# A change to a kernel

A Trainium2 kernel in Tile for eight cores. Each change is traced through the code before it is run; then its result is given, and at the end why.

## The inputs

From the reference program:

~~~python
D_MODEL = 1024
BATCH = 1
SEQ = 256
DEPTH = 2
N_MIXERS = 2
HEAD_DIM = 64
N_HEADS = D_MODEL // HEAD_DIM
ATTN_WIDTH = N_HEADS * HEAD_DIM
ROPE_THETA = 10000.0
NORM_EPS = 1e-6
NSA_KV_HEADS = 2
NSA_GROUP = N_HEADS // NSA_KV_HEADS
NSA_KV_WIDTH = NSA_KV_HEADS * HEAD_DIM
NSA_BRANCHES = 3
CMP_LEN = 32
CMP_STRIDE = 16
CMP_HIDDEN = 256
SLC_LEN = 64
SLC_TOP = 16
WIN_LEN = 512
NSA_IN = ATTN_WIDTH + 6 * NSA_KV_WIDTH + ATTN_WIDTH + NSA_BRANCHES * N_HEADS
SLC_Q_BLOCK = 32
WIN_Q_BLOCK = 128
DIL_PATTERNS = ((128, 1), (512, 4), (2048, 16))
DIL_GROUP_HEADS = (N_HEADS - 2 * (N_HEADS // 3), N_HEADS // 3, N_HEADS // 3)
DIL_IN = 4 * ATTN_WIDTH
DIL_Q_BLOCK = 32
kernel_name = "hybrid_nsa_dilated_adaln_trunk"
_drawn_inputs = setup_float32
def setup_float32(seed: int = 0) -> dict:
    key = jax.random.key(0)
    ks = jax.random.split(key, 16)
    n_a = len(range(0, DEPTH, N_MIXERS))
    n_b = len(range(1, DEPTH, N_MIXERS))
    D = D_MODEL
    def nrm(k, shape, s):
        return jax.random.normal(k, shape, jnp.float32) * s
    return {
        "x": nrm(ks[0], (BATCH, SEQ, D), 1.0),
        "c": nrm(ks[1], (BATCH, D), 1.0),
        "norm_g": 1.0 + nrm(ks[2], (DEPTH, D), 0.05),
        "ada_w": nrm(ks[3], (DEPTH, D, 3 * D), 0.5 * D ** -0.5),
        "ada_b": nrm(ks[4], (DEPTH, 3 * D), 0.02),
        "nsa_w_in": nrm(ks[5], (n_a, D, NSA_IN), D ** -0.5),
        "nsa_pe_k": nrm(ks[6], (n_a, CMP_LEN, HEAD_DIM), 0.1),
        "nsa_pe_v": nrm(ks[7], (n_a, CMP_LEN, HEAD_DIM), 0.1),
        "nsa_ck_w1": nrm(ks[8], (n_a, CMP_LEN * HEAD_DIM, CMP_HIDDEN), (CMP_LEN * HEAD_DIM) ** -0.5),
        "nsa_ck_w2": nrm(ks[9], (n_a, CMP_HIDDEN, HEAD_DIM), CMP_HIDDEN ** -0.5),
        "nsa_cv_w1": nrm(ks[10], (n_a, CMP_LEN * HEAD_DIM, CMP_HIDDEN), (CMP_LEN * HEAD_DIM) ** -0.5),
        "nsa_cv_w2": nrm(ks[11], (n_a, CMP_HIDDEN, HEAD_DIM), CMP_HIDDEN ** -0.5),
        "nsa_w_out": nrm(ks[12], (n_a, ATTN_WIDTH, D), ATTN_WIDTH ** -0.5),
        "dil_w_in": nrm(ks[13], (n_b, D, DIL_IN), D ** -0.5),
        "dil_w_out": nrm(ks[14], (n_b, ATTN_WIDTH, D), ATTN_WIDTH ** -0.5),
        "final_g": 1.0 + nrm(ks[15], (D,), 0.05),
    }
def setup_float32(seed=0):
    import zlib
    import numpy as np
    out = dict(_drawn_inputs(seed))
    spreads = {}
    factors = {'norm_g': 5.12,
     'ada_b': 4.402,
     'nsa_pe_k': 8.0,
     'nsa_pe_v': 8.0,
     'nsa_ck_w1': 4.085,
     'nsa_ck_w2': 4.026}
    for name, (base, spread) in spreads.items():
        noise = np.random.default_rng([zlib.crc32(name.encode()), seed]).standard_normal(out[name].shape)
        drawn = base * np.exp(spread * noise) if base else spread * noise
        out[name] = jnp.asarray(drawn.astype(out[name].dtype))
    for name, factor in factors.items():
        out[name] = (out[name] * factor).astype(out[name].dtype)
    return out
def setup_inputs():
    return {k: jnp.asarray(v).astype(jnp.bfloat16) for k, v in setup_float32(0).items()}
~~~

## The kernel

This version passes the check below. Parts that the changes do not touch are left out, as marked.

~~~python
import numpy as np
import ml_dtypes
import concourse.bass as bass
from concourse import mybir
BF = mybir.dt.bfloat16
FH = mybir.dt.float16
F32 = mybir.dt.float32
FR = mybir.dt.float32r
ACT = mybir.ActivationFunctionType
ALU = mybir.AluOpType
AX = mybir.AxisListType
GROUPS = [list(range(8))]
BIG = -1.0e30
ALL8 = ("core_a", "core_b", "hbm")
IN4 = ("core_b", "hbm")
def input_shard_spec():
    return {
        "ada_w": (None, None, ALL8),
        "ada_b": (None, ALL8),
        "nsa_ck_w1": (None, IN4, None),
        "nsa_cv_w1": (None, IN4, None),
        "nsa_pe_k": (None, IN4, None),
        "nsa_pe_v": (None, IN4, None),
    }
def _bf(a):
    return np.ascontiguousarray(np.asarray(a, np.float32).astype(ml_dtypes.bfloat16))
def _consts():
# ... lines 28 to 30 left out
    inv = 10000.0 ** (-np.arange(half, dtype=np.float64) / half)
    ang = np.arange(256)[None, :] * inv[:, None]
    bm = (p[:, None] % 32 == p[None, :] % 32).astype(np.float32) / 1024.0
    q = p[:, None]
    k = p[None, :]
    caus = np.where(k <= q, 0.0, BIG)
    causT = caus.T
    cmpm = np.zeros((128, 2, 2, 15), np.float32)
    for t in range(2):
        ok = (16 * np.arange(15) + 31)[None, :] <= (t * 128 + p)[:, None]
        cmpm[:, 0, t] = np.where(ok, 0.0, BIG)
        cmpm[:, 1, t] = ok[:, 0:1]
# ... lines 43 to 49 left out
    f32c = cmpm.reshape(128, 60).astype(np.float32)
    selb = np.zeros((8, 2, 128), np.float32)
    for b in range(2):
        for m in range(128):
            selb[2 * (m // 32) + b, b, m] = 1.0
    smalls = np.zeros((6, 1024), np.float32)
    for i in range(4):
# ... lines 57 to 68 left out
    for core in range(8):
        for h in range(2):
            win, dil = pat[grp[2 * core + h]]
            d = np.arange(256)[:, None] - np.arange(256)[None, :]
            m = np.where((d >= 0) & (d <= win) & (d % dil == 0), 0.0, BIG)
            masks[core, :, h] = np.concatenate([m[:128, :128], m[128:, :128], m[128:, 128:]], 1)
    return dict(
        f32c=f32c,
        csc=_bf(csc),
        bfc=_bf(np.concatenate([ident, caus, causT, bm], 1)),
        selb=selb.reshape(8, 256),
        smalls=_bf(smalls),
        repj=repj,
        corec=_bf(masks.reshape(8, 128, 768)),
    )
def kernel(tc, ins, outs):
    nc = tc.nc
    V, S, P, T, SP = nc.vector, nc.scalar, nc.gpsimd, nc.tensor, nc.sync
    dr = {k: nc.inline_tensor(v, name="c_" + k) for k, v in _consts().items()}
    with tc.sbuf_pool(name="sb", bufs=1) as sb, tc.psum_pool(name="ps", bufs=8) as ps, tc.manual_schedule():
        def tl(name, shape, dt=F32):
            return sb.tile(shape, dt, name=name)
        def bank(name, shape, dt=F32):
            return ps.tile(shape, dt, name=name, tag="bank")
        def hold(dst, src):
            V.tensor_copy(dst, src)
# ... lines 95 to 97 left out
        def open_hub(outs_):
            hub.outs = outs_
            hub.cm = tc.collective(replica_groups=GROUPS, shared_outs=outs_, sems=len(outs_))
            hub.cc = hub.cm.__enter__()
            hub.n = 0
        def send(dst, src, **kw):
            k = hub.n
            hub.n += 1
            inc = hub.cc.remote_dma_broadcast_einops(dst, src, remote_sem=hub.cc.sems[k], **kw)
            return k, inc, dst
        def recv(tok):
            k, inc, dst = tok
            hub.cc.wait_inc(hub.cc.sems[k], inc, acquire=[dst])
        AGP = dict(repeat="R p f -> S p R f")
        A2A = dict(rearrange="R p S f -> S p R f")
        def mm(out, lhsT, rhs, start, stop, **kw):
            T.matmul(out, lhsT, rhs, start=start, stop=stop, skip_group_check=True, **kw)
# ... lines 115 to 130 left out
        smalls = tl("smalls", [128, 1024], BF)
        selb = tl("selb", [8, 2, 128])
        rcn = tl("rcn", [32, 144])
        repj = tl("repj", [32, 128], FR)
        cn = rcn[:, 128:144]
        wo0 = tl("wo0", [128, 8, 128], BF)
# ... lines 137 to 142 left out
        S.dma_start(out=rowc[:], in_=ins["c"][0].rearrange("(c p) -> c p", p=128))
        S.dma_start(out=bfc[:, 0:128], in_=dr["bfc"][:, 0:128])
        def load_ada(l, h0, h1):
            for hh in range(h0, h1):
                SP.dma_start(out=ada[:, l, 2 * hh:2 * hh + 2, :],
                             in_=ins["ada_w"][l, 256 * hh:256 * hh + 256, :].rearrange("(c p) n -> p c n", p=128))
        def cols(off, n):
            return w_in[:, bass.ds(off, n)].rearrange("(c p) n -> p c n", p=128)
# ... lines 151 to 173 left out
        def loads_wz():
            SP.dma_start(out=f32c[:], in_=dr["f32c"][:, :])
            for i in range(2):
                SP.dma_start(out=wv[:, 4 * i:4 * i + 4, 134:262],
                             in_=cols(pid * 128 + 1792, 128)[:, 4 * i:4 * i + 4, :])
        wdl = ins["dil_w_in"][0].rearrange("(c p) (k n) -> p c k n", p=128, k=4)
        def load_wd(ids):
            for i in ids:
                for c in range(0, 8, 4):
                    SP.dma_start(out=wd[:, c:c + 4, i, :], in_=wdl[:, c:c + 4, i, bass.ds(pid * 128, 128)])
        wsrc = ins["nsa_w_out"][0].rearrange("(c p) n -> p c n", p=128)
        def load_wo0(i):
            SP.dma_start(out=wo0[:, 4 * i:4 * i + 4, :], in_=wsrc[:, 4 * i:4 * i + 4, bass.ds(pid * 128, 128)])
        def loads_w2():
            load_ada(1, 0, 4)
            load_wo0(0)
            load_wo0(1)
            SP.dma_start(out=smalls[0:6, :], in_=dr["smalls"][:, :])
            SP.dma_start(out=selb[:], in_=dr["selb"][:, :].rearrange("p (a b) -> p a b", a=2))
            load_wd((1,))
        def loads_w3():
            load_wd((2,))
            SP.dma_start(out=corec[:], in_=dr["corec"][bass.ds(pid, 1), :, :].rearrange("a p n -> (a p) n"))
            load_wd((3,))
            SP.dma_start(out=rcn[:], in_=dr["repj"][:, :])
            src = ins["dil_w_out"][0].rearrange("(c p) n -> p c n", p=128)
            for c in range(8):
                SP.dma_start(out=wo1[:, c, :], in_=src[:, c, :])
            for j in range(4):
                SP.dma_start(out=fgb[32 * j:32 * j + 32, :],
                             in_=ins["final_g"][256 * j:256 * j + 256].unsqueeze(0).to_broadcast([32, 256]))
# ... lines 205 to 218 left out
        xr = tl("xr", [128, 8, 32])
        ozr1 = tl("ozr1", [128, 8, 32], FH)
        ozs1 = tl("ozs1", [128, 8, 64], FH)
        evo = tl("evo", [128, 8, 256], BF)
        open_hub([modall[0][:], evp[:], modall[1][:], ozr[:, 0], ozr[:, 1], evh[:, 0], evh[:, 1], evs[:],
                  xr[:], ozs1[:], ozr1[:], evo[0:32], evo[32:64], evo[64:96], evo[96:128]])
        fz = tl("fz", [128, 512], BF)
        V.memset(fz[:], 0.0)
        nfill = [0]
        def fill(n, w=512):
            nfill[0] += 1
            f = bank("fill%d" % nfill[0], [128, 512])
            for _ in range(n):
                mm(f[:, 0:w], fz[:, 0:128], fz[:, 0:w], True, True)
# ... lines 233 to 249 left out
        V.memset(vaug[:, :, :, 64:65], 1.0)
        vaug1 = tl("vaug1", [128, 2, 2, 65], FH)
        V.memset(vaug1[:, :, :, 64:65], 1.0)
        onesh = tl("onesh", [128, 64], FH)
        V.memset(onesh[:], 1.0)
# ... lines 255 to 261 left out
        V.tensor_copy(e2h[:], e2b[:])
        oz5 = tl("oz5", [128, 2, 32], FH)
        V.memset(oz5[:], 0.0)
        nmT1 = tl("nmT1", [128, 256], BF)
        P.memset(smalls[:], 0.0)
        P.memset(nmT1[:], 0.0)
        idf = tl("idf", [128, 128])
        perm = tl("perm", [128, 128])
        pv4 = perm[:].rearrange("p (a b c) -> p a b c", a=2, b=2)
# ... lines 271 to 273 left out
        junk2 = tl("junk2", [128, 1024])
        fill(5)
        colps = bank("colps", [128, 32], BF)
        T.transpose(colps[:, 0:8], rowc[:, :], idb[0:8, 0:8])
# ... lines 278 to 286 left out
        V.tensor_copy(cols_sb[:, 0:8], colps[:, 0:8])
        S.activation(th[:], cT, ACT.Tanh, scale=0.5)
        for i in range(2):
            S.dma_start(out=wks[:, :, i, :], in_=cols((pidS // 4) * 64 + (1024 + 256 * (i + 1)), 64))
        V.scalar_tensor_tensor(junk2[:, 0:448], x_sb[:, 1, 576:1024], 1.0, x_sb[:, 1, 576:1024], ALU.mult, ALU.mult,
                               accum_out=ss[:, 2:3])
        V.scalar_tensor_tensor(sc32[:], th[:], 1.0, cT, ALU.add, ALU.mult)
        V.tensor_add(ss[:, 1:2], ss[:, 1:2], ss[:, 2:3])
        V.tensor_scalar(sc[:, :, 0], sc32[:], 0.5, None, ALU.mult)
        ms = tl("ms", [128, 2])
        V.tensor_scalar(ms[:], ss[:, 0:2], 1.0 / 1024.0, 1e-6, ALU.mult, ALU.add)
        V.scalar_tensor_tensor(sc[:, :, 1], sc32[:], 0.5, sc[:, :, 0], ALU.mult, ALU.subtract)
        rstd = tl("rstd", [128, 2])
        P.tensor_tensor(rstd[:], ms[:], nhalf[:], ALU.pow)
        P.tensor_copy(idf[:], idb)
        P.tensor_copy(wkc[0:1, 0, 0, 0:1], idf[0:1, 0:1])
        for b in range(2):
            P.tensor_copy(pv4[:, :, b, :], iv4[:, :, 1 - b, :])
        idfr = tl("idfr", [128, 128], FR)
        idh = tl("idh", [128, 128], FH)
        V.tensor_copy(idh[:], idb)
        A = [tl("A0", [128, 8]), tl("A1", [128, 8])]
        fl = [m[:].rearrange("p r j -> p (r j)") for m in modall]
        m3 = [tl("m30", [128, 3]), tl("m31", [128, 3])]
        def mod_mm(l, c0=0, c1=8, mp=None):
            if mp is None:
                mp = bank("mp%d" % l, [128, 3, 2])
                for j in range(3):
                    mm(mp[:, j, 0:1], rowb[:], idb[0:6, 3 * l + j:3 * l + j + 1], j == 0, False)
            for c in range(c0, c1):
                for j in range(3):
                    mm(mp[:, j, :], ada[:, l, c, 128 * j:128 * j + 128], sc[:, c, :], False, c == 7)
            return mp
        def mod_sum(l, mp):
            V.tensor_reduce(m3[l][:], mp[:], axis=AX.X, op=ALU.add)
        def mod_ag(l):
            recv(send(modall[l][:], m3[l][:], **AGP))
        def mod_a(l):
            V.scalar_tensor_tensor(A[l][:], fl[l][:, 8:16], 1.0, gT[:, l, :], ALU.add, ALU.mult)
        fill(2)
        xo = bank("xo", [128, 256])
        for t in range(2):
# ... lines 329 to 331 left out
        for t in range(2):
            V.tensor_scalar(dg[:, t, 0, :], idb, rstd[:, t:t + 1], None, ALU.mult)
        mp0 = mod_mm(0)
        V.scalar_tensor_tensor(dg[:, 0, 1, :], idb, rstd[:, 0:1], dg[:, 0, 0, :], ALU.mult, ALU.subtract)
# ... lines 336 to 341 left out
        hhi = tl("hhi", [128, 8, 256], FH)
        hf = tl("hf", [128, 8, 256], FR)
        wkcf = tl("wkcf", [128, 8, 128], FR)
        wksf = tl("wksf", [128, 8, 128], FR)
        wqf = tl("wqf", [128, 8, 128], FR)
        for i in range(4):
            P.tensor_copy(wksf[:, 2 * i:2 * i + 2], wks[:, 2 * i:2 * i + 2].rearrange("p c a b -> p c (a b)"))
# ... lines 349 to 361 left out
        for c in order:
            if (c // 2) % 2:
                V.tensor_scalar(hf[:, c, :], xhs[c], A[0][:, c:c + 1], fl[0][:, c:c + 1], ALU.mult, ALU.add)
            else:
                S.activation(hf[:, c, :], xhs[c], ACT.Identity, bias=fl[0][:, c:c + 1], scale=A[0][:, c:c + 1])
        S.activation(cs_sb[:], cs_ps[:], ACT.Copy)
        pkc = bank("pkc", [128, 256])
        pks = bank("pks", [128, 256])
        pq = bank("pq", [128, 256])
        def cseq(o):
            return (order[0], order[-1]) if o is pks else (0, 7)
        def proj(o, w, c):
            mm(o[:], w[:, c, :], hf[:, c, :], c == cseq(o)[0], c == cseq(o)[1])
# ... lines 375 to 378 left out
        x32 = tl("x32", [128, 2, 256])
        rr = tl("rr", [128, 2, 256], FR)
        ta = tl("ta", [128, 2, 256])
        tb = tl("tb", [128, 2, 256])
        kx = tl("kx", [128, 256], FR)
        sw = [bank("sw0", [128, 256]), bank("sw1", [128, 256])]
        for c in order:
            proj(pks, wksf, c)
        S.activation(x32[:, 0, :], pks[:], ACT.Copy)
        for i in range(2, 4):
            V.tensor_copy(wkcf[:, 2 * i:2 * i + 2], wkc[:, 2 * i:2 * i + 2].rearrange("p c a b -> p c (a b)"))
        for c in order[0:3]:
            V.tensor_copy(hhi[:, c, :], hf[:, c, :])
        S.activation(wqf[:, 4:6], wq[:, 4:6], ACT.Copy)
        V.tensor_copy(wqf[:, 6:8], wq[:, 6:8])
        for c in range(8):
            proj(pkc, wkcf, c)
        pet_ps = bank("pet_ps", [128, 8], BF)
        S.activation(kcs[:, 0, 0:232], pkc[:, bass.ds((pidS % 4) * 8, 232)], ACT.Copy)
        V.tensor_tensor(ta[:, 0, :], x32[:, 0, :], cosT, ALU.mult)
        V.tensor_tensor(kcs[:, 1, 0:232], pkc[:, bass.ds((pidV % 4) * 8, 232)], kcs[:, 0, 0:232], ALU.subtract)
        for c in order[3:6]:
            V.tensor_copy(hhi[:, c, :], hf[:, c, :])
        xres = tl("xres", [128, 256])
        S.activation(xres[:], xo[:], ACT.Copy)
        for c in range(8):
            proj(pq, wqf, c)
        mm(sw[0][:], perm[:], x32[:, 0, :], True, True)
        T.transpose(pet_ps[:], pe[:], idb[0:8, 0:8])
        S.activation(x32[:, 1, :], pq[:], ACT.Copy, scale=0.125)
        V.tensor_tensor(tb[:, 0, :], sw[0][:], sinT, ALU.mult)
        V.tensor_copy(kcs[:, 0, 240:248], pet_ps[:])
        P.tensor_tensor(rr[:, 0, :], ta[:, 0, :], tb[:, 0, :], ALU.add)
        q32 = x32[:, 1, :]
        qr = rr[:, 1, :]
# ... lines 414 to 416 left out
        def compress(kv, l0, l1):
            r0 = 64 * kv
            for l in range(l0, l1):
                for ch in range(2):
                    mm(pre_ps[kv][:, ch], w1[r0:r0 + 64, l, 128 * ch:128 * ch + 128], prev[r0:r0 + 64, :, 0:16, l],
                       l == 0 and ch == 0, l == 7)
        part = tl("part", [128, 2, 2, 15])
        peb = tl("peb", [128, 2, 2])
        def comp_red(kv):
            V.tensor_reduce(part[:, kv], pre_ps[kv][:, :, :, 0:15].rearrange("p c a n -> p c n a"),
                            axis=AX.X, op=ALU.add)
            V.tensor_copy(peb[:, kv, :], pre_ps[kv][:, :, 0, 15])
        def kk(h, b):
            return kr if h == b else kx[:]
# ... lines 431 to 433 left out
        PT = {(t, h): tl("PT%d%d" % (t, h), [128, 2, t + 1, 128], FH) for t in range(2) for h in range(2)}
        ptp = {}
        def s_max(t, h):
            nk = 128 * (t + 1)
            s = sps[t, h] = bank("s%d%d" % (t, h), [128, 2, 256])
            hs = slice(64 * h, 64 * h + 64)
            for b in (h, 1 - h):
                mm(s[:, b, 0:nk], qr[hs, 128 * t:128 * t + 128], kk(h, b)[hs, 0:nk], (b == h), False)
            for b in range(2):
                mm(s[:, b, 128 * t:128 * t + 128], idb, caus, False, True)
            V.tensor_reduce(negm[:, t, 2 * h:2 * h + 2], s[:, :, 0:nk], axis=AX.X, op=ALU.max, negate=True)
        def p_exp(t, h):
            for b in range(2):
                S.activation(Ps[t, h][:, b, :], sps[t, h][:, b, 0:128 * (t + 1)], ACT.Exp,
                             bias=negm[:, t, 2 * h + b:2 * h + b + 1])
        def p_T(t, h):
            ptp[t, h] = bank("pt%d%d" % (t, h), [128, 2, t + 1, 128], FH)
            for b in range(2):
                for kb in range(t + 1):
                    T.transpose(ptp[t, h][:, b, kb, :], Ps[t, h][:, b, 128 * kb:128 * kb + 128], idh[:])
        def p_cp(t, h, act):
            if act:
                S.activation(PT[t, h][:], ptp[t, h][:], ACT.Copy)
            else:
                V.tensor_copy(PT[t, h][:], ptp[t, h][:])
# ... lines 459 to 462 left out
        def v_mm(t):
            for c in range(8):
                mm(pv[:, t, :], hhi[:, c, 128 * t:128 * t + 128], wv[:, c, 0:134], c == 0, c == 7)
# ... lines 466 to 468 left out
        compress(1, 0, 8)
        S.activation(kx[0:64, :], rr[64:128, 0, :], ACT.Copy)
        S.activation(kx[64:128, :], rr[0:64, 0, :], ACT.Copy)
        fill(3)
        V.tensor_tensor(tb[:, 1, :], sw[1][:], sinT, ALU.mult)
        V.tensor_tensor(rr[:, 1, :], ta[:, 1, :], tb[:, 1, :], ALU.add)
        comp_red(0)
        comp_red(1)
        V.tensor_tensor(part[:], part[:], peb[:].unsqueeze(3).to_broadcast([128, 2, 2, 15]), ALU.add)
        tk_evp = send(evp[:], part[:].rearrange("p a b c -> p (a b c)"), **AGP)
        hold(f32c[0:1, 0:1], part[0:1, 0, 0, 0:1])
# ... lines 480 to 486 left out
        for t in range(2):
            P.tensor_scalar(dgr0[:, t, :], idf[:], rstd[:, t:t + 1], None, ALU.mult)
        inv0 = tl("inv0", [128, 2])
        V.scalar_tensor_tensor(inv0[:], ms[:], 32.0, rstd[:], ALU.mult, ALU.mult)
# ... lines 491 to 499 left out
        hidh = tl("hidh", [128, 2, 2, 2, 15], FH)
        V.tensor_reduce(pre[:], evp[:, bass.ds((pidV // 4) * 4, 4), :].rearrange("p r f -> p f r"), axis=AX.X, op=ALU.add)
        p_exp(1, 0)
        S.activation(pth[:], pre[:], ACT.Tanh, scale=0.5)
        s_max(1, 1)
        V.scalar_tensor_tensor(hid32[:], pth[:], 1.0, pre[:], ALU.add, ALU.mult)
        hv = hid32[:].rearrange("p (a b c) -> p a b c", a=2, b=2)
        V.scalar_tensor_tensor(hidh[:, 0].rearrange("p a b c -> p (a b c)"), pth[:], 1.0, pre[:], ALU.add, ALU.mult)
        P.tensor_tensor(hidh[:, 1], hv, hidh[:, 0], ALU.subtract)
        s_max(0, 1)
# ... lines 510 to 514 left out
        p_T(0, 0)
        p_cp(1, 0, False)
        kc_ps = bank("kc_ps", [128, 16])
        n = 0
# ... lines 519 to 527 left out
        for h in range(2):
            V.tensor_scalar(kbd[64 * h:64 * h + 64, h, :], kc_ps[64 * h:64 * h + 64, 0:15], 0.5, None, ALU.mult)
        P.tensor_copy(idfr[:], idf[:])
        cmb = tl("cmb", [128, 2, 2, 15], BF)
        P.tensor_copy(cmb[:], cmpm[:, 0].unsqueeze(2).to_broadcast([128, 2, 2, 15]))
        p_cp(0, 0, True)
        for h in range(2):
            V.tensor_scalar(vbd[32 * h:32 * h + 15, 64 * h:64 * h + 64], vc_ps[32 * h:32 * h + 15, :], 0.5, None,
                            ALU.mult)
        v_mm(1)
        sc_ps = bank("sc_ps", [128, 2, 2, 15])
        for t in range(2):
            mm(sc_ps[:, t].rearrange("p h n -> p (h n)"), q32[:, 128 * t:128 * t + 128],
               kbd[:].rearrange("p h n -> p (h n)"), t == 0, False)
        mm(sc_ps[:].rearrange("p t h n -> p (t h n)"), idb, cmb[:].rearrange("p t h n -> p (t h n)"), False, True)
        p_T(1, 1)
        p_T(0, 1)
        S.activation(gtt[:], pv[:, :, 128:134], ACT.Tanh, scale=0.5)
        S.activation(vaug[:, :, :, 0:64], pv[:, :, 0:128].rearrange("p t (b d) -> p t b d", b=2), ACT.Copy)
        scm = tl("scm", [128, 2, 2, 15])
        mxc = tl("mxc", [128, 2, 2])
        denc = tl("denc", [128, 2, 2])
        V.tensor_reduce(mxc[:], sc_ps[:], axis=AX.X, op=ALU.max)
        V.tensor_scalar(gt[:], gtt[:], 0.5, 0.5, ALU.mult, ALU.add)
        V.tensor_tensor(scm[:], sc_ps[:], mxc[:].unsqueeze(3).to_broadcast([128, 2, 2, 15]), ALU.subtract)
        gtv = gt[:].rearrange("p t (h b) -> p t h b", h=2)
# ... lines 554 to 556 left out
        S.activation(scm[:], scm[:], ACT.Exp)
        p_cp(1, 1, False)
        zt = tl("zt", [128, 256])
        z32 = tl("z32", [128, 256])
        sz = tl("sz", [128, 256])
        ob = [bank("o0", [128, 4, 65]), bank("o1", [128, 4, 65])]
        def o_mm(t):
            for b in range(2):
                for h in range(2):
                    for kb in range(t + 1):
                        mm(ob[t][:, 2 * b + h, :], PT[t, h][:, b, kb, :], vaug[:, kb, b, :],
                           b == 0 and h == 0 and kb == 0, kb == t)
        for c in range(4):
            mm(pz[:], wv[:, c, 134:262], hhi[:, c, :], c == 0, c == 7)
# ... lines 571 to 584 left out
        def cf_rec(t):
            V.reciprocal(cf[:, t], ob[t][:, :, 64].rearrange("p (b h) -> p b h", h=2))
        def cf_mul(t):
            V.tensor_tensor(cf[:, t], cf[:, t], gtv[:, t, :, 1:3].rearrange("p h b -> p b h"), ALU.mult)
        def om_mul(t):
            V.tensor_tensor(om[:, t], ob[t][:, :, 0:64],
                            cf[:, t].rearrange("p b h -> p (b h)").unsqueeze(2).to_broadcast([128, 4, 64]), ALU.mult)
        cfc = tl("cfc", [128, 2, 2])
        cf_rec(0)
        V.tensor_reduce(denc[:], scm[:], axis=AX.X, op=ALU.add)
        cf_mul(0)
        V.reciprocal(cfc[:], denc[:])
# ... lines 597 to 600 left out
        om_mul(0)
        om_mul(1)
        S.activation(zt[:], pz[:], ACT.Tanh, scale=0.5)
        S.activation(z32[:], pz[:], ACT.Copy, scale=0.5)
        V.scalar_tensor_tensor(sz[:], zt[:], 1.0, z32[:], ALU.add, ALU.mult)
        fill(1)
        et_ps = bank("et_ps", [64, 2, 128], FH)
        for t in range(2):
            T.transpose(et_ps[:, t, :], ec[:, t].rearrange("p h n -> p (h n)"), idh[:])
        ecT = tl("ecT", [64, 256], FH)
        S.activation(ecT[:], et_ps[:].rearrange("p t q -> p (t q)"), ACT.Copy)
        ozps = [bank("ozp%d" % t, [128, 128]) for t in range(2)]
        for t in range(2):
            for b in range(2):
                mm(ozps[t][:], om[:, t, 2 * b:2 * b + 2, :].rearrange("p h d -> p (h d)"), idh[:], b == 0, False)
        for t in range(2):
            mm(ozps[t][:], vbd[:], ecT[:, 128 * t:128 * t + 128], False, True)
            V.tensor_tensor(ozT[:, t, :], ozps[t][:], sz[:, 128 * t:128 * t + 128], ALU.mult)
            toks.append(send(ozr[:, t], ozT[:, t, :], **AGP))
        mp1 = mod_mm(1)
        mod_sum(1, mp1)
        tk_m1 = send(modall[1][:], m3[1][:], **AGP)
        hold(wd[0:1, 0, 0, 0:1], ozT[0:1, 1, 0:1])
        load_wd((0,))
        rb0_ps = bank("rb0_ps", [128, 256])
        mm(rb0_ps[:], ones1[:], dgr0[:].rearrange("p t q -> p (t q)"), True, True)
        S.activation(rbc0[:], rb0_ps[:], ACT.Copy)
        recv(toks[0])
        recv(toks[1])
        recv(tk_m1)
        fill(1)
        yT = bank("yT", [128, 256])
        a1own = tl("a1own", [128, 1])
        bw_ps = bank("bw_ps", [128, 4, 2])
        bw = tl("bw", [128, 4])
        def bias_mm(ids, first):
            for i in ids:
                for c in range(8):
                    mm(bw_ps[:, i, :], wd[:, c, i, :], bhl[:, c, :], first and i == ids[0] and c == 0, c == 7)
        stp = bank("stp", [128, 2])
        toks = []
        bp_ps = bank("bp_ps", [128, 2])
        bp = tl("bp", [128, 2])
        gp = bank("gp", [8, 128])
        gb = bank("gb", [128, 2, 128])
        gs = tl("gs", [8, 128])
        gateb = tl("gateb", [128, 256])
        for t in range(2):
            ts = slice(128 * t, 128 * t + 128)
            for r in range(8):
                mm(yT[:, ts], wo0[:, r, :], ozr[:, t, r, :], r == 0, r == 7)
            V.scalar_tensor_tensor(xn[:, ts], yT[:, ts], gcol[:, 0:1], xres[:, ts], ALU.mult, ALU.add)
            if t == 0:
                V.scalar_tensor_tensor(a1own[:], fl[1][:, bass.ds(pidV + 8, 1)], 1.0, g1own[:], ALU.add, ALU.mult)
            V.scalar_tensor_tensor(hs2[:, ts], xn[:, ts], a1own[:, 0:1], rbc0[:, ts], ALU.mult, ALU.mult)
            S.activation(sq[:, ts], xn[:, ts], ACT.Square)
            if t == 0:
                T.transpose(gp[:], fl[1][:, 16:24], idf[:])
                S.activation(gs[:], gp[:], ACT.Copy)
                toks.append(send(evh[:, 0], hs2[:, ts], **AGP))
                bhl = tl("bhl", [128, 8, 2], BF)
                V.tensor_copy(bhl[:, :, 0], fl[1][:, 0:8])
                V.tensor_tensor(bhl[:, :, 1], fl[1][:, 0:8], bhl[:, :, 0], ALU.subtract)
        fill(2)
        for t in range(2):
            mm(stp[:, t:t + 1], sq[:, 128 * t:128 * t + 128], onec[:], True, True)
        V.tensor_scalar(st[:], stp[:], 128e-6, None, ALU.add)
        toks.append(send(evs[:], st[:], **AGP))
        toks.append(send(evh[:, 1], hs2[:, 128:256], **AGP))
        hold(wd[0:1, 0, 2, 0:1], st[0:1, 0:1])
        loads_w3()
        toks.append(send(xr[:], xn[:].rearrange("p (s f) -> p s f", s=8), **A2A))
        p1 = [bank("pq1", [128, 256]), bank("pk1", [128, 256])]
        bias_mm((0, 1), True)
        V.tensor_reduce(bw[:, 0:2], bw_ps[:, 0:2, :], axis=AX.X, op=ALU.add)
        V.tensor_scalar(bw[:, 0:1], bw[:, 0:1], 0.125, None, ALU.mult)
        recv(toks[0])
        recv(toks[1])
        def proj1(t, i):
            for c in range(8):
                mm(p1[i][:, 128 * t:128 * t + 128], wd[:, c, i, :], evh[:, t, c, :], c == 0, c == 7)
        proj1(0, 1)
        mm(bp_ps[:], perm[:], bw[:, 0:2], True, True)
        proj1(0, 0)
        ms1 = tl("ms1", [128, 2])
        V.tensor_reduce(ms1[:], evs[:].rearrange("p r t -> p t r"), axis=AX.X, op=ALU.add)
        V.tensor_copy(bp[:], bp_ps[:])
        rb1 = tl("rb1", [128, 2, 256], FR)
        rbt = tl("rbt", [128, 2, 256])
        V.tensor_scalar(rb1[:, 1, :], cosT, bw[:, 1:2], None, ALU.mult)
        rs1 = tl("rs1", [128, 2])
        P.tensor_tensor(rs1[:], ms1[:], nhalf[:], ALU.pow)
        dgr = tl("dgr", [128, 2, 128])
        for t in range(2):
            V.tensor_scalar(dgr[:, t, :], idf[:], rs1[:, t:t + 1], inv0[:, t:t + 1], ALU.mult, ALU.mult)
        V.scalar_tensor_tensor(rb1[:, 1, :], sinT, bp[:, 1:2], rb1[:, 1, :], ALU.mult, ALU.add)
        P.tensor_scalar(rbt[:, 0, :], cosT, bw[:, 0:1], None, ALU.mult)
        P.tensor_scalar(rbt[:, 1, :], sinT, bp[:, 0:1], None, ALU.mult)
        P.tensor_tensor(rb1[:, 0, :], rbt[:, 0, :], rbt[:, 1, :], ALU.add)
        rs1v = tl("rs1v", [128, 2])
        V.tensor_tensor(rs1v[:], rs1[:], inv0[:], ALU.mult)
        rb_ps = bank("rb_ps", [128, 256])
        pv1 = bank("pv1", [128, 2, 128])
        pz1 = bank("pz1", [128, 256])
        sw1 = [bank("sw10", [128, 256]), bank("sw11", [128, 256])]
        y32 = tl("y32", [128, 2, 256])
        ta1 = tl("ta1", [128, 2, 256], FR)
        tb1 = tl("tb1", [128, 2, 256], FR)
        recv(toks[2])
        recv(toks[3])
        proj1(1, 1)
        proj1(1, 0)
        qr1 = tl("qr1", [128, 256], FR)
        kr1 = tl("kr1", [128, 256], FR)
        rbc = tl("rbc", [128, 256])
        S.activation(y32[:, 1, :], p1[1][:], ACT.Copy)
        S.activation(y32[:, 0, :], p1[0][:], ACT.Copy, scale=0.125)
        mm(rb_ps[:], ones1[:], dgr[:].rearrange("p t q -> p (t q)"), True, True)
        mm(sw1[1][:], perm[:], y32[:, 1, :], True, True)
        mm(sw1[0][:], perm[:], y32[:, 0, :], True, True)
        for b in range(2):
            mm(gb[:, b, :], selb[:, b, :], gs[:], True, True)
        S.activation(gateb[:], gb[:].rearrange("p b n -> p (b n)"), ACT.Copy, scale=3.0)
        cosr = tl("cosr", [128, 256])
        sinr = tl("sinr", [128, 256])
        rrp = bank("rrp", [128, 2, 256])
        V.tensor_tensor(sinr[:], rb_ps[:], sinT, ALU.mult)
        V.tensor_tensor(cosr[:], rb_ps[:], cosT, ALU.mult)
        for i in (1, 0):
            V.tensor_tensor(tb1[:, i, :], sw1[i][:], sinr[:], ALU.mult)
            V.tensor_tensor(ta1[:, i, :], y32[:, i, :], cosr[:], ALU.mult)
        for k, x in enumerate((rb1, tb1, ta1)):
            mm(rrp[:, 1, :], idfr[:], x[:, 1, :], k == 0, k == 2)
        for k, x in enumerate((rb1, tb1)):
            mm(rrp[:, 0, :], idfr[:], x[:, 0, :], False, k == 1)
        S.activation(kr1[:], rrp[:, 1, :], ACT.Copy)
        S.activation(rbc[:], rb_ps[:], ACT.Copy)
        V.tensor_tensor(qr1[:], ta1[:, 0, :], rrp[:, 0, :], ALU.add)
        for c in range(8):
            mm(pv1[:, 0, :], evh[:, 0, c, :], wd[:, c, 2, :], c == 0, c == 7)
        for c in range(8):
            mm(pv1[:, 1, :], evh[:, 1, c, :], wd[:, c, 2, :], c == 0, c == 7)
        x1n = tl("x1n", [128, 256], FR)
        mk = corec[:].rearrange("p (h n) -> p h n", h=2)
        negm1 = tl("negm1", [128, 2, 2], BF)
        negf1 = tl("negf1", [128, 2, 2])
        Ps1 = tl("Ps1", [128, 2, 384], FH)
        Pd = tl("Pd", [128, 2, 384], FH)
        for h in range(2):
            hs = slice(64 * h, 64 * h + 64)
            s = bank("s1_%d" % h, [128, 384])
            mm(s[:, 0:128], qr1[hs, 0:128], kr1[hs, 0:128], True, False)
            mm(s[:, 128:384], qr1[hs, 128:256], kr1[hs, :], False, False)
            mm(s[:], idb, mk[:, h, :], False, True)
            V.tensor_reduce(negm1[:, 0, h:h + 1], s[:, 0:128], axis=AX.X, op=ALU.max, negate=True)
            V.tensor_reduce(negm1[:, 1, h:h + 1], s[:, 128:384], axis=AX.X, op=ALU.max, negate=True)
            V.tensor_copy(negf1[:, :, h:h + 1], negm1[:, :, h:h + 1])
            for t in range(2):
                cs1 = slice(0, 128) if t == 0 else slice(128, 384)
                S.activation(Ps1[:, h, cs1], s[:, cs1], ACT.Exp, bias=negf1[:, t, h:h + 1])
        for c in range(8):
            mm(pz1[:], wd[:, c, 3, :], evh[:, :, c, :], c == 0, c == 7)
        nm1_ps = bank("nm1_ps", [2, 2, 128], BF)
        for h in range(2):
            pt = bank("pt1_%d" % h, [128, 384], FH)
            for kb in range(3):
                T.transpose(pt[:, 128 * kb:128 * kb + 128], Ps1[:, h, 128 * kb:128 * kb + 128], idh[:])
            V.tensor_copy(Pd[:, h, :], pt[:])
            if h == 0:
                bias_mm((2, 3), False)
                for t in range(2):
                    T.transpose(nm1_ps[:, t, :], negm1[:, t, :], idb)
                S.activation(nmT1[0:2, :], nm1_ps[:].rearrange("p t q -> p (t q)"), ACT.Copy)
        for t in range(2):
            S.activation(vaug1[:, t, :, 0:64], pv1[:, t, :].rearrange("p (h d) -> p h d", h=2), ACT.Copy,
                         scale=rs1v[:, t:t + 1])
        V.tensor_reduce(bw[:, 2:4], bw_ps[:, 2:4, :], axis=AX.X, op=ALU.add)
        bzh = tl("bzh", [128, 1])
        V.tensor_scalar(bzh[:], bw[:, 3:4], 0.5, None, ALU.mult)
        zu = tl("zu", [128, 256])
        V.tensor_tensor(zu[:], pz1[:], rbc[:], ALU.mult)
        zt1 = tl("zt1", [128, 256])
        z321 = tl("z321", [128, 256])
        S.activation(zt1[:], zu[:], ACT.Tanh, scale=0.5, bias=bzh[:, 0:1])
        S.activation(z321[:], zu[:], ACT.Identity, scale=0.5, bias=bzh[:, 0:1])
        pay = tl("pay", [128, 8, 32], FH)
        pst = tl("pst", [128, 8, 64], FH)
        mr_ps = bank("mr_ps", [128, 256])
        mm(mr_ps[:], selm, nmT1[:], True, True)
        sz1 = tl("sz1", [128, 256])
        V.scalar_tensor_tensor(sz1[:], zt1[:], 1.0, z321[:], ALU.add, ALU.mult)
        S.activation(pst[:, :, 32:64].bitcast(BF), mr_ps[:].rearrange("p (s f) -> p s f", s=8), ACT.Copy)
        o1 = [bank("oA", [128, 2, 65]), bank("oB", [128, 2, 65])]
        dT = bank("dT", [128, 256])
        for t in range(2):
            for h in range(2):
                mm(o1[t][:, h, :], Pd[:, h, 128 * t:128 * t + 128], vaug1[:, 0, h, :], h == 0, t == 0)
                if t == 1:
                    mm(o1[t][:, h, :], Pd[:, h, 256:384], vaug1[:, 1, h, :], False, True)
        for h in range(2):
            hs = slice(64 * h, 64 * h + 64)
            mm(dT[hs, :], onesh[:], Pd[:, h, 0:256], True, False, tile_position=(0, 64 * h))
            mm(dT[hs, 128:256], onesh[:], Pd[:, h, 256:384], False, True, tile_position=(0, 64 * h))
        S.activation(pst[:, :, 0:32], dT[:].rearrange("p (s f) -> p s f", s=8), ACT.Copy)
        rd = tl("rd", [128, 2, 2])
        om1 = tl("om1", [128, 2, 2, 64], FH)
        for t in range(2):
            V.reciprocal(rd[:, t], o1[t][:, :, 64])
        for t in range(2):
            V.tensor_tensor(om1[:, t], o1[t][:, :, 0:64], rd[:, t].unsqueeze(2).to_broadcast([128, 2, 64]), ALU.mult)
        ozp1 = bank("ozq", [128, 256], FH)
        for t in range(2):
            T.transpose(ozp1[:, 128 * t:128 * t + 128], om1[:, t].rearrange("p h d -> p (h d)"), idh[:])
        xnat = bank("xnat", [128, 256])
        for r in range(8):
            j = r // 2
            mm(xnat[32 * j:32 * j + 32, 128 * (r % 2):128 * (r % 2) + 128], xr[:, r, :], idf[:], True, True,
               tile_position=(0, 32 * j))
        tk_st = send(ozs1[:], pst[:], **A2A)
        V.scalar_tensor_tensor(pay[:], ozp1[:].rearrange("p (s f) -> p s f", s=8), bw[:, 2:3],
                               sz1[:].rearrange("p (s f) -> p s f", s=8), ALU.add, ALU.mult)
        S.activation(x1n[:], xnat[:], ACT.Copy)
        bm = tl("bm", [128, 128], FR)
        P.tensor_copy(repj[:], rcn[:, 0:128])
        P.tensor_copy(bm[:], bfc[:, 384:512])
        fill(2)
        tk_oz = send(ozr1[:], pay[:], **A2A)
        recv(tk_st)
        recv(tk_oz)
        mn = bank("mn", [32, 2, 16])
        for r in range(8):
            mm(mn[:, 0, 2 * r:2 * r + 2], ozs1[:, r, 32:64].bitcast(BF), e2b[:], r == 0, True)
        for r in range(8):
            mm(mn[:, 1, 2 * r:2 * r + 2], ozs1[:, r, 0:32], e2h[:], False, True)
        mnb = tl("mnb", [32, 1])
        V.tensor_reduce(mnb[:], mn[:, 0, :], axis=AX.X, op=ALU.min)
        dcn = tl("dcn", [32, 16])
        V.tensor_tensor(dcn[:], mn[:, 1, :], cn, ALU.mult)
        ew = tl("ew", [32, 16])
        S.activation(ew[:], mn[:, 0, :], ACT.Exp, scale=-1.0, bias=mnb[:, 0:1])
        S.activation(warm[:, 1:2], ones1[:, 0:1], ACT.Sqrt)
        for i in range(2):
            V.tensor_copy(oz5[64 * i:64 * i + 64, i, :], ozr1[64 * i:64 * i + 64, 5, 0:32])
        y = [bank("y%d" % i, [128, 256]) for i in range(3)]
        lists = [[ozr1[:, r, 0:32] for r in range(3)], [ozr1[:, 3, 0:32], ozr1[:, 4, 0:32], oz5[:, 0, :]],
                 [oz5[:, 1, :], ozr1[:, 6, 0:32], ozr1[:, 7, 0:32]]]
        wr = [[0, 1, 2], [3, 4, 5], [5, 6, 7]]
        for g in range(3):
            for i in range(3 if g < 2 else 2):
                for j in range(4):
                    mm(y[g][32 * j:32 * j + 32, :], lists[g][i], wo1[:, wr[g][i], 256 * j:256 * j + 256],
                       i == 0, i == 2, tile_position=(0, 32 * j))
        for j in range(4):
            mm(y[2][32 * j:32 * j + 32, :], lists[2][2], wo1[:, 7, 256 * j:256 * j + 256], False, True,
               tile_position=(0, 32 * j))
        G = tl("G", [128, 3, 256], FR)
        V.tensor_tensor(G[:, 0, :], y[0][:], gateb[:], ALU.mult)
        wg = tl("wg", [32, 4], FR)
        ej = tl("ej", [32, 2, 16])
        for g, (a0, a1) in enumerate(((0, 6), (6, 11), (11, 16), (0, 16))):
            V.scalar_tensor_tensor(ej[:, g // 3, a0:a1], ew[:, a0:a1], 1.0, dcn[:, a0:a1], ALU.mult, ALU.mult,
                                   accum_out=wg[:, g:g + 1])
        alp = bank("alp", [128, 4])
        mm(alp[:], repj[:], wg[:], True, True)
        V.tensor_tensor(G[:, 1, :], y[1][:], gateb[:], ALU.mult)
        V.tensor_tensor(G[:, 2, :], y[2][:], gateb[:], ALU.mult)
        alb = tl("alb", [128, 4])
        V.tensor_copy(alb[:], alp[:])
        dga = tl("dga", [128, 4, 128], FR)
        for g in (0, 2):
            S.activation(dga[:, g, :], idf[:], ACT.Copy, scale=alb[:, g:g + 1])
        for g in (3, 1):
            V.tensor_scalar(dga[:, g, :], idf[:], alb[:, g:g + 1], None, ALU.mult)
        epw = tl("epw", [128, 1])
        V.scalar_tensor_tensor(epw[:], alb[:, 3:4], 1e-6, alb[:, 3:4], ALU.mult, ALU.mult)
        x2 = bank("x2", [128, 256])
        mm(x2[:], dga[:, 3, :], x1n[:], True, False)
        for g in range(3):
            mm(x2[:], dga[:, g, :], G[:, g, :], False, g == 2)
        s1 = tl("s1", [128, 1], FR)
        with nc.allow_low_precision(reason="row sums feed one fp32r matmul"):
            S.activation(junk[:, 0:256], x2[:], ACT.Square, accum_out=s1[:, 0:1])
        mps = bank("mps", [128, 1])
        mm(mps[:], bm[:], s1[:], True, True)
        rs2 = tl("rs2", [128, 1])
        S.activation(rs2[:], mps[:, 0:1], ACT.Sqrt, bias=epw[:, 0:1])
        V.reciprocal(rs2[:], rs2[:])
        fin = tl("fin", [128, 256], BF)
        V.scalar_tensor_tensor(fin[:], x2[:], rs2[:, 0:1], fgb[:], ALU.mult, ALU.mult)
        ov = outs[0][0].rearrange("(r t) (j n) -> j t r n", t=32, n=256)
        toks = [send(evo[32 * j:32 * j + 32], fin[32 * j:32 * j + 32], **AGP) for j in range(4)]
        for j in range(4):
            recv(toks[j])
            (SP, S)[j % 2].dma_start(out=ov[j], in_=evo[32 * j:32 * j + 32])
        hub.cm.__exit__(None, None, None)
~~~

## The check

Each version is built for the chip and then run in the instruction-level simulator with its race detector on. The run must end, and the outputs must be finite and agree with the reference within bounds. A version can fail by a data race, a semaphore race, a deadlock, NaN or inf, wrong values, a read of memory that it has not written, or a refusal by the build. The simulator fills memory that was never written with NaN and refuses most reads of bytes that still belong to an earlier tile. Tile gives a tile its slot at its first write; tiles of one tag take their slots in the order in which the code first writes them, while other ready work may be reordered; a deadlock over slots is found when the kernel is built. The race detector takes semaphore waits and drains, with what follows from them, as order. Queue order serves between TensorE's matmuls and transposes, except in the row-tile case below; on another engine it does not order a compute instruction's write after an earlier compute instruction's read, whatever the distance. It also counts as data races, when nothing orders them, two engines on one PSUM bank and 32-partition quadrant, reads included; two matmuls from different row tiles of one tiling mode into one bank and quadrant; and two Pool instructions in which different Q7 cores both read or both write the same 16 partitions, the cores being counted from each operand's start partition. A wait on an engine's compute instruction covers its earlier compute instructions. Most reads of SBUF or PSUM bytes last written under another tensor's name are refused, padding included.

## Change 1, to the kernel above

~~~diff
--- before.py
+++ after.py
@@ -718,28 +718,28 @@
         mm(rb_ps[:], ones1[:], dgr[:].rearrange("p t q -> p (t q)"), True, True)
         mm(sw1[1][:], perm[:], y32[:, 1, :], True, True)
         mm(sw1[0][:], perm[:], y32[:, 0, :], True, True)
-        for b in range(2):
-            mm(gb[:, b, :], selb[:, b, :], gs[:], True, True)
-        S.activation(gateb[:], gb[:].rearrange("p b n -> p (b n)"), ACT.Copy, scale=3.0)
         cosr = tl("cosr", [128, 256])
         sinr = tl("sinr", [128, 256])
-        rrp = bank("rrp", [128, 2, 256])
+        rrp = [bank("rrp%d" % i, [128, 256]) for i in range(2)]
         V.tensor_tensor(sinr[:], rb_ps[:], sinT, ALU.mult)
         V.tensor_tensor(cosr[:], rb_ps[:], cosT, ALU.mult)
         for i in (1, 0):
             V.tensor_tensor(tb1[:, i, :], sw1[i][:], sinr[:], ALU.mult)
             V.tensor_tensor(ta1[:, i, :], y32[:, i, :], cosr[:], ALU.mult)
-        for k, x in enumerate((rb1, tb1, ta1)):
-            mm(rrp[:, 1, :], idfr[:], x[:, 1, :], k == 0, k == 2)
-        for k, x in enumerate((rb1, tb1)):
-            mm(rrp[:, 0, :], idfr[:], x[:, 0, :], False, k == 1)
-        S.activation(kr1[:], rrp[:, 1, :], ACT.Copy)
-        S.activation(rbc[:], rb_ps[:], ACT.Copy)
-        V.tensor_tensor(qr1[:], ta1[:, 0, :], rrp[:, 0, :], ALU.add)
         for c in range(8):
             mm(pv1[:, 0, :], evh[:, 0, c, :], wd[:, c, 2, :], c == 0, c == 7)
+        for k, x in enumerate((rb1, tb1, ta1)):
+            mm(rrp[1][:], idfr[:], x[:, 1, :], k == 0, k == 2)
+        for k, x in enumerate((rb1, tb1)):
+            mm(rrp[0][:], idfr[:], x[:, 0, :], k == 0, k == 1)
+        S.activation(kr1[:], rrp[1][:], ACT.Copy)
+        S.activation(rbc[:], rb_ps[:], ACT.Copy)
+        V.tensor_tensor(qr1[:], ta1[:, 0, :], rrp[0][:], ALU.add)
         for c in range(8):
             mm(pv1[:, 1, :], evh[:, 1, c, :], wd[:, c, 2, :], c == 0, c == 7)
+        for t in range(2):
+            S.activation(vaug1[:, t, :, 0:64], pv1[:, t, :].rearrange("p (h d) -> p h d", h=2), ACT.Copy,
+                         scale=rs1v[:, t:t + 1])
         x1n = tl("x1n", [128, 256], FR)
         mk = corec[:].rearrange("p (h n) -> p h n", h=2)
         negm1 = tl("negm1", [128, 2, 2], BF)
@@ -760,35 +760,30 @@
                 S.activation(Ps1[:, h, cs1], s[:, cs1], ACT.Exp, bias=negf1[:, t, h:h + 1])
         for c in range(8):
             mm(pz1[:], wd[:, c, 3, :], evh[:, :, c, :], c == 0, c == 7)
+        zu = tl("zu", [128, 256])
+        V.tensor_tensor(zu[:], pz1[:], rbc[:], ALU.mult)
         nm1_ps = bank("nm1_ps", [2, 2, 128], BF)
+        pt1 = [bank("pt1_%d" % h, [128, 384], FH) for h in range(2)]
         for h in range(2):
-            pt = bank("pt1_%d" % h, [128, 384], FH)
             for kb in range(3):
-                T.transpose(pt[:, 128 * kb:128 * kb + 128], Ps1[:, h, 128 * kb:128 * kb + 128], idh[:])
-            V.tensor_copy(Pd[:, h, :], pt[:])
+                T.transpose(pt1[h][:, 128 * kb:128 * kb + 128], Ps1[:, h, 128 * kb:128 * kb + 128], idh[:])
+            V.tensor_copy(Pd[:, h, :], pt1[h][:])
             if h == 0:
                 bias_mm((2, 3), False)
                 for t in range(2):
                     T.transpose(nm1_ps[:, t, :], negm1[:, t, :], idb)
                 S.activation(nmT1[0:2, :], nm1_ps[:].rearrange("p t q -> p (t q)"), ACT.Copy)
-        for t in range(2):
-            S.activation(vaug1[:, t, :, 0:64], pv1[:, t, :].rearrange("p (h d) -> p h d", h=2), ACT.Copy,
-                         scale=rs1v[:, t:t + 1])
-        V.tensor_reduce(bw[:, 2:4], bw_ps[:, 2:4, :], axis=AX.X, op=ALU.add)
-        bzh = tl("bzh", [128, 1])
-        V.tensor_scalar(bzh[:], bw[:, 3:4], 0.5, None, ALU.mult)
-        zu = tl("zu", [128, 256])
-        V.tensor_tensor(zu[:], pz1[:], rbc[:], ALU.mult)
+                V.tensor_reduce(bw[:, 2:4], bw_ps[:, 2:4, :], axis=AX.X, op=ALU.add)
+                bzh = tl("bzh", [128, 1])
+                V.tensor_scalar(bzh[:], bw[:, 3:4], 0.5, None, ALU.mult)
         zt1 = tl("zt1", [128, 256])
         z321 = tl("z321", [128, 256])
         S.activation(zt1[:], zu[:], ACT.Tanh, scale=0.5, bias=bzh[:, 0:1])
-        S.activation(z321[:], zu[:], ACT.Identity, scale=0.5, bias=bzh[:, 0:1])
         pay = tl("pay", [128, 8, 32], FH)
         pst = tl("pst", [128, 8, 64], FH)
         mr_ps = bank("mr_ps", [128, 256])
         mm(mr_ps[:], selm, nmT1[:], True, True)
-        sz1 = tl("sz1", [128, 256])
-        V.scalar_tensor_tensor(sz1[:], zt1[:], 1.0, z321[:], ALU.add, ALU.mult)
+        P.tensor_scalar(z321[:], zu[:], 0.5, bzh[:, 0:1], ALU.mult, ALU.add)
         S.activation(pst[:, :, 32:64].bitcast(BF), mr_ps[:].rearrange("p (s f) -> p s f", s=8), ACT.Copy)
         o1 = [bank("oA", [128, 2, 65]), bank("oB", [128, 2, 65])]
         dT = bank("dT", [128, 256])
@@ -808,6 +803,11 @@
             V.reciprocal(rd[:, t], o1[t][:, :, 64])
         for t in range(2):
             V.tensor_tensor(om1[:, t], o1[t][:, :, 0:64], rd[:, t].unsqueeze(2).to_broadcast([128, 2, 64]), ALU.mult)
+        for b in range(2):
+            mm(gb[:, b, :], selb[:, b, :], gs[:], True, True)
+        S.activation(gateb[:], gb[:].rearrange("p b n -> p (b n)"), ACT.Copy, scale=3.0)
+        sz1 = tl("sz1", [128, 256])
+        V.scalar_tensor_tensor(sz1[:], zt1[:], 1.0, z321[:], ALU.add, ALU.mult)
         ozp1 = bank("ozq", [128, 256], FH)
         for t in range(2):
             T.transpose(ozp1[:, 128 * t:128 * t + 128], om1[:, t].rearrange("p h d -> p (h d)"), idh[:])
@@ -823,7 +823,6 @@
         bm = tl("bm", [128, 128], FR)
         P.tensor_copy(repj[:], rcn[:, 0:128])
         P.tensor_copy(bm[:], bfc[:, 384:512])
-        fill(2)
         tk_oz = send(ozr1[:], pay[:], **A2A)
         recv(tk_st)
         recv(tk_oz)
@@ -840,7 +839,7 @@
         S.activation(ew[:], mn[:, 0, :], ACT.Exp, scale=-1.0, bias=mnb[:, 0:1])
         S.activation(warm[:, 1:2], ones1[:, 0:1], ACT.Sqrt)
         for i in range(2):
-            V.tensor_copy(oz5[64 * i:64 * i + 64, i, :], ozr1[64 * i:64 * i + 64, 5, 0:32])
+            P.tensor_copy(oz5[64 * i:64 * i + 64, i, :], ozr1[64 * i:64 * i + 64, 5, 0:32])
         y = [bank("y%d" % i, [128, 256]) for i in range(3)]
         lists = [[ozr1[:, r, 0:32] for r in range(3)], [ozr1[:, 3, 0:32], ozr1[:, 4, 0:32], oz5[:, 0, :]],
                  [oz5[:, 1, :], ozr1[:, 6, 0:32], ozr1[:, 7, 0:32]]]
@@ -866,17 +865,17 @@
         V.tensor_tensor(G[:, 2, :], y[2][:], gateb[:], ALU.mult)
         alb = tl("alb", [128, 4])
         V.tensor_copy(alb[:], alp[:])
-        dga = tl("dga", [128, 4, 128], FR)
+        dga = [tl("dga%d" % g, [128, 128], FR) for g in range(4)]
         for g in (0, 2):
-            S.activation(dga[:, g, :], idf[:], ACT.Copy, scale=alb[:, g:g + 1])
+            S.activation(dga[g][:], idf[:], ACT.Copy, scale=alb[:, g:g + 1])
         for g in (3, 1):
-            V.tensor_scalar(dga[:, g, :], idf[:], alb[:, g:g + 1], None, ALU.mult)
+            V.tensor_scalar(dga[g][:], idf[:], alb[:, g:g + 1], None, ALU.mult)
         epw = tl("epw", [128, 1])
         V.scalar_tensor_tensor(epw[:], alb[:, 3:4], 1e-6, alb[:, 3:4], ALU.mult, ALU.mult)
         x2 = bank("x2", [128, 256])
-        mm(x2[:], dga[:, 3, :], x1n[:], True, False)
+        mm(x2[:], dga[3][:], x1n[:], True, False)
         for g in range(3):
-            mm(x2[:], dga[:, g, :], G[:, g, :], False, g == 2)
+            mm(x2[:], dga[g][:], G[:, g, :], False, g == 2)
         s1 = tl("s1", [128, 1], FR)
         with nc.allow_low_precision(reason="row sums feed one fp32r matmul"):
             S.activation(junk[:, 0:256], x2[:], ACT.Square, accum_out=s1[:, 0:1])
~~~

### Trace

1. Hunks, in order.
   - The `gb` matmuls and the `gateb` activation leave their place after `sw1`.
   - `rrp` becomes two tiles, `rrp0` and `rrp1`, each [128, 256] F32, tag "bank". `pv1[:, 0]` moves ahead of the `rrp` matmuls. The `vaug1` activations move to just after `pv1[:, 1]`.
   - `zu` moves to just after `pz1`. The `pt1` tiles become a list. The `bw[:, 2:4]` reduce and `bzh` move into `h == 0`. `z321` goes from ScalarE to Pool. `sz1` moves down.
   - `gb`, `gateb` and `sz1` reappear after `om1`.
   - `fill(2)` before `tk_oz` is removed.
   - The two `oz5` copies go from VectorE to Pool, on partitions 0-63 and 64-127.
   - `dga` becomes four [128, 128] FR tiles.

2. Slots of tag "bank", 8 in all, counted by first write up to last reader. Before `rb_ps`, `bw_ps` is live, and `p1[0]` and `p1[1]` end at the `y32` activations. Then `rb_ps`, `sw11` and `sw10` make 4. `pv1` makes 5 at most, and the `tb1` products release both `sw1` banks. `rrp1` and `rrp0` add two, so the peak stays at or below 7. `kr1`, `rbc` and `qr1` free three, and the `vaug1` activations free `pv1`. Can a first write wait for a tile whose last reader stands later? No.

3. Later slots. `s1_0` and `s1_1` end with their Exp calls. `pz1` ends at `zu`. The first writes then run `pt1_0`, `nm1_ps`, `pt1_1`, with `bw_ps` freed inside `h == 0`. `mr_ps`, `oA`, `oB` and `dT` follow, then `gb` after `om1`, with `mr_ps` and `dT` read on ScalarE before `gateb`. `ozq`, `xnat`, `mn`, `y0..2`, `alp`, `x2` and `mps` stay under 8. No slot cycle is visible.

4. `rrp` flags. The old `rrp[:, 0, :]` used `start=False` because its bank-mate's start had cleared the bits. In the new form each tile has its own bank and its own `k == 0` start: `k = 0, 1, 2` for tile 1, `k = 0, 1` for tile 0. `qr1` still adds `ta1[:, 0, :]` to `rrp[0]`. The sums are the same.

5. `pv1` holds two groups in one bank. Group 0 (`c = 0..7`) ends before group 1's start. The Trainium skill's PSUM page says a `first_mm` clears bits and not data, so `pv1[:, 0]` survives with the `rrp` matmuls in between, which sit in other banks. `vaug1` reads after `c = 7` of group 1. `rs1v` is written well before, from `rs1` and `inv0`. Values hold.

6. `bw_ps`. `bias_mm((2, 3), False)` writes columns that the first group's start left clear, and `V.tensor_reduce(bw[:, 2:4], bw_ps[:, 2:4, :]...)` follows it in the code. `bzh` reads `bw[:, 3:4]` next. No later access to `bw_ps` exists. Tile's dependency gives the wait.

7. `z321` on Pool: `P.tensor_scalar(z321[:], zu[:], 0.5, bzh[:, 0:1], ALU.mult, ALU.add)`. All operands are SBUF F32: `zu` comes from VectorE out of PSUM, and `bzh` is [128, 1]. Pool touches no PSUM. The value 0.5·zu + bzh equals the old Identity with scale 0.5 and bias. `sz1` reads `zt1` and `z321`, a cross-engine wait that Tile supplies. Closed by `V.scalar_tensor_tensor(sz1[:], zt1[:], 1.0, z321[:], ...)` standing after both writers.

8. `gateb`. `gs` was written in the `t == 0` block and `selb` was loaded in `loads_w2`. Both have their own names in a `bufs=1` pool and keep their bytes. The first reader of `gateb` is `G[:, 0, :]`, far below. It is written before its first read.

9. `fill(2)` held only its own bank and wrote dummy products. No reader waited on it, so nothing needed goes with it. The four `dga` tiles are each written once, and `mm(x2[:], dga[g][:], ...)` names the same matrices as before. Size is unchanged at 2048 bytes per partition.

10. `oz5` on Pool. For `i = 0`: `P.tensor_copy(oz5[0:64, 0, :], ozr1[0:64, 5, 0:32])`. With cores counted from the operand's start, cores 0-3 take partitions 0-63. For `i = 1` the operands start at 64, so cores 0-3 take partitions 64-127. The two copies do not share a 16-partition group. The V memset of `oz5` and the matmul reads are cross-engine and get waits. The FH dtype is the same on both sides.

11. Does another Pool instruction put a different core on partitions 64-127? The nearest one before is `P.tensor_copy(bm[:], bfc[:, 384:512])`, over 128 partitions from start 0. There core 4 reads and writes 64-79, core 5 80-95, core 6 96-111 and core 7 112-127. In the `i = 1` copy core 0 reads and writes 64-79, core 1 80-95, and so on. Different cores both read, and both write, the same 16 partitions. The check counts such a pair without asking for common bytes.

12. Is that pair ordered? Waits before the `oz5` copy: `ozr1` arrives through `recv(tk_oz)`, whose send reads `pay`, which follows `sz1`, which waits on the Pool `z321`. That chain covers `z321` and earlier Pool work. `bm` stands after `z321` on Pool, and its only printed reader is `mm(mps[:], bm[:], s1[:], ...)`, after `x2`. Nothing before `oz5` waits on `bm`, and it shares no bytes with `oz5` or `ozr1`. Program order does not help: the skill's GPSIMD page says that consecutive Pool instructions are not a barrier between Q7 cores, and a core starts its next share as soon as its own is done.

13. Could `send(ozr1[:], pay[:])` supply the order by itself? It stands after `bm`, but the printed `send` passes destination, source, semaphore and the `A2A` pattern, with no operand tying it to `bm`. The engine behind it is not visible, so an order through it cannot be claimed. `repj` covers only partitions 0-31 on cores 0 and 1, so it agrees with `i = 0` and does not meet `i = 1`.

14. Before the change the `oz5` copies ran on VectorE, and every printed Pool operand starts at partition 0. The offset start at 64 is therefore new on Pool, and it is the access that changes the core mapping.

15. Weighing. Banks, flags, values and writers all close. The remaining fault is the pair `bm` copy / `oz5` copy at `i = 1`: different Q7 cores on partitions 64-127 with no wait between. It does not depend on timing, because the detector goes by order. The doubt is whether the send's issue brings an order, or whether the detector wants shared bytes. The forecast is a data race.

Verdict before the run: it fails with a data race (chance of passing: 33 in 100).

### Result

The version passed the check.

## Why change 1 passed

A near version read memory that it had not written, or went out of bounds:

~~~text
concourse.bass_interp.WorkerFailure: Worker process crashed during simulation: 1 (exit code 1), 2 (exit code 1), 4 (exit code 1), 5 (exit code 1), 6 (exit code 1), 7 (exit code 1), 8 (exit code 1)
Worker 1 raised RuntimeError: Attempt to read data for psum tensor pv1_848 (id: 52) accessed memory that's potentially conflicting with
- pq_355 (line 92, id: 13)
(The other workers' errors are in this exception's `raised`, and on stderr.)
~~~

From that version to this one (the hunks that bear on the fault; 7 others are left out):

~~~diff
--- before.py
+++ after.py
@@ -735,10 +735,10 @@
         S.activation(kr1[:], rrp[1][:], ACT.Copy)
         S.activation(rbc[:], rb_ps[:], ACT.Copy)
-        for t in range(2):
-            S.activation(vaug1[:, t, :, 0:64], pv1[:, t, :].rearrange("p (h d) -> p h d", h=2), ACT.Copy,
-                         scale=rs1v[:, t:t + 1])
         V.tensor_tensor(qr1[:], ta1[:, 0, :], rrp[0][:], ALU.add)
         for c in range(8):
             mm(pv1[:, 1, :], evh[:, 1, c, :], wd[:, c, 2, :], c == 0, c == 7)
+        for t in range(2):
+            S.activation(vaug1[:, t, :, 0:64], pv1[:, t, :].rearrange("p (h d) -> p h d", h=2), ACT.Copy,
+                         scale=rs1v[:, t:t + 1])
         x1n = tl("x1n", [128, 256], FR)
         mk = corec[:].rearrange("p (h n) -> p h n", h=2)
~~~

The place most easily broken is the move of the `vaug1` loop. It reads `pv1[:, t, :]` for t = 0 and 1, so both halves must be written first. `pv1` is [128, 2, 128] F32, 1024 bytes of a bank per partition, and the two halves come from separate matmul groups.

In the passing version the loop follows `mm(pv1[:, 1, :], evh[:, 1, c, :], wd[:, c, 2, :], c == 0, c == 7)`, whose c = 0 to 7 fill the second 512 bytes. `pv1[:, 0, :]` is written earlier, and the second group's start clears bits, not data, as the Trainium skill's PSUM page states.

In the near version the loop stood before those eight matmuls. Its t = 1 activation read bytes that nothing had yet written as `pv1`. The slot had belonged to `pq`, also 1024 bytes, hence "psum tensor pv1_848" in conflict with "pq_355". The message names no instruction, so the t = 1 activation is the likely reader. Before this change the loop stood after the `Pd` transposes, far below both groups.

The deciding rule comes from the check and the message: most reads of bytes last written under another tensor's name are refused, and the read of `pv1` here is one. Tile can order a read only after writes that the code has already issued.

The trace in hindsight. Steps 12 and 15 went wrong. Step 12 asserted "Nothing before `oz5` waits on `bm`", step 13 conceded only that an order through the send "cannot be claimed", which holds for what is printed, and step 15 nevertheless counted a race that "does not depend on timing". An order left unproved was treated as an order shown absent.

The printed code showed more. The `oz5` copies read `ozr1`, which `recv(tk_oz)` acquires. Each sender adds 2 and 16 is the full count, so it includes this core's own push, and `tk_oz = send(ozr1[:], pay[:], **A2A)` stands after `P.tensor_copy(bm[:], bfc[:, 384:512])`. Even if the push is issued by Pool, this does not show that the wait covers `bm`: the check's rule speaks of a wait on an engine's compute instruction, and the push is none. What orders the pair is not shown; the issuing engine is not printed, and the chip's behaviour here was not run. The core mapping in step 11 is right.

Step 5 closed the `pv1` risk correctly but was not named as the riskiest access.

To carry over. When a reader of a PSUM tile filled by several matmul groups is moved up, check that every group it reads stands before it. Before calling two Pool instructions unordered, do not treat an order left unproved as an order shown absent.
